# A change to a kernel

A Trainium2 kernel in raw Bass. Each change is traced through the code before it is run; then its result is given, and at the end why.

## The inputs

From the reference program:

~~~python
D_MODEL = 1024
BATCH = 1
SEQ = 1024
DEPTH = 1
DEC_BATCH = 8
DEC_SEQ = 1
PAST_LEN = 4096
PAGE_SIZE = 128
N_GROUPS = 4
W_GRP = D_MODEL // N_GROUPS
HEAD_DIM = 64
H_A = W_GRP // HEAD_DIM
H_C = W_GRP // HEAD_DIM
H_M = 4
HEAD_DIM_M = W_GRP // H_M
G_B = 4
GB_DIM = W_GRP // G_B
CHUNK = 128
QBLK = 128
C_PAIRS = ((128, 1), (512, 4), (2048, 16))
C_WIN = 2048
N_MEM = 256
N_BUCKETS = 32
MAX_DIST = 2048
CONV_W = 3
D_FF = ((8 * D_MODEL // 3 + 127) // 128) * 128
FORGET_BIAS_MEAN = 2.0
EPS = 1e-6
NEG = -1e30
PROJ_WIDTHS = (W_GRP, W_GRP, W_GRP, H_A, W_GRP, W_GRP, W_GRP, W_GRP, W_GRP, W_GRP)
D_IN = sum(PROJ_WIDTHS)
kernel_name = 'hybrid_fox_sgu_dilated_mem_decoder_step'
_drawn_inputs = setup_inputs
def setup_inputs(seed: int = 0) -> dict:
    key = jax.random.key(seed)
    ks = iter(jax.random.split(key, 40))
    def nrm(shape, scale=1.0):
        return scale * jax.random.normal(next(ks), shape, jnp.float32)
    n_pages = PAST_LEN // PAGE_SIZE
    n_used = DEC_BATCH * n_pages
    n_pool = n_used + (n_used + 3) // 4
    cw = min(C_WIN, PAST_LEN)
    page_table = jax.random.permutation(next(ks), n_pool)[:n_used].reshape(DEC_BATCH, n_pages).astype(jnp.int32)
    return {
        'x_prompt': nrm((BATCH, SEQ, D_MODEL)),
        'x_sample': nrm((DEC_BATCH, DEC_SEQ, D_MODEL)),
        'mem_prompt': nrm((BATCH, N_MEM, D_MODEL)),
        'cache_a_k': nrm((DEPTH, n_pool, PAGE_SIZE, H_A, HEAD_DIM)),
        'cache_a_v': nrm((DEPTH, n_pool, PAGE_SIZE, H_A, HEAD_DIM)),
        'cache_a_logf': jax.nn.log_sigmoid(FORGET_BIAS_MEAN + nrm((DEPTH, n_pool, PAGE_SIZE, H_A))),
        'cache_c_k': nrm((DEPTH, DEC_BATCH, cw, H_C, HEAD_DIM)),
        'cache_c_v': nrm((DEPTH, DEC_BATCH, cw, H_C, HEAD_DIM)),
        'cache_mem_k': nrm((DEPTH, DEC_BATCH, N_MEM, H_M, HEAD_DIM_M)),
        'cache_mem_v': nrm((DEPTH, DEC_BATCH, N_MEM, H_M, HEAD_DIM_M)),
        'state_ffn_conv': nrm((DEPTH, DEC_BATCH, CONV_W - 1, 2 * D_FF)),
        'page_table': page_table,
        'norm_mix': 1.0 + nrm((DEPTH, D_MODEL), 0.02),
        'w_in': nrm((DEPTH, D_MODEL, D_IN), D_MODEL ** -0.5),
        'b_forget': FORGET_BIAS_MEAN + nrm((DEPTH, H_A), 0.5),
        'qk_gain': 1.0 + nrm((DEPTH, 6, HEAD_DIM), 0.02),
        'w_spatial': nrm((DEPTH, G_B, CHUNK, CHUNK), CHUNK ** -0.5),
        'b_spatial': 1.0 + nrm((DEPTH, G_B, CHUNK), 0.1),
        'rel_bias': nrm((N_BUCKETS, H_C), 0.1),
        'norm_mem': 1.0 + nrm((DEPTH, D_MODEL), 0.02),
        'w_mem_kv': nrm((DEPTH, D_MODEL, 2 * W_GRP), D_MODEL ** -0.5),
        'norm_out': 1.0 + nrm((DEPTH, D_MODEL), 0.02),
        'w_out': nrm((DEPTH, D_MODEL, D_MODEL), D_MODEL ** -0.5),
        'norm_ffn': 1.0 + nrm((DEPTH, D_MODEL), 0.02),
        'w_up': nrm((DEPTH, D_MODEL, 2 * D_FF), D_MODEL ** -0.5),
        'conv_w': nrm((DEPTH, CONV_W, 2 * D_FF), CONV_W ** -0.5),
        'conv_b': nrm((DEPTH, 2 * D_FF), 0.02),
        'w_down': nrm((DEPTH, D_FF, D_MODEL), D_FF ** -0.5),
    }
def setup_inputs(seed=0):
    import zlib
    import numpy as np
    out = dict(_drawn_inputs(seed))
    spreads = {}
    factors = {'norm_mix': 2.825,
     'norm_mem': 2.837,
     'norm_out': 3.573,
     'norm_ffn': 2.936,
     'conv_b': 5.106}
    for name, (base, spread) in spreads.items():
        noise = np.random.default_rng([zlib.crc32(name.encode()), seed]).standard_normal(out[name].shape)
        drawn = base * np.exp(spread * noise) if base else spread * noise
        out[name] = jnp.asarray(drawn.astype(out[name].dtype))
    for name, factor in factors.items():
        out[name] = (out[name] * factor).astype(out[name].dtype)
    return out
~~~

## The kernel

This version passes the check below. Parts that the changes do not touch are left out, as marked.

~~~python
import math
import numpy as np
import concourse.bass as bass
from concourse import mybir
from concourse.alu_op_type import AluOpType as ALU
from contextlib import ExitStack
P = 128
DM, SEQ, NSAMP, NMEM = 1024, 1024, 8, 256
COLS = NSAMP + SEQ
KC = DM // P
NT = SEQ // P
WG, HD, NH = 256, 64, 4
# ... lines 13 to 15 left out
PAGES, PSZ, NPOOL = 32, 128, 320
# ... lines 17 to 22 left out
ATT, DIL, MEMG = 0, 1, 2
# ... lines 24 to 67 left out
for _n, _w in (("conv", 4 * 2 * FT), ("gain", 4 * KC), ("g", 6 * HD), ("bs", 4), ("bf", 4),
               ("w00", 4), ("b0", 4), ("rb0", 4)):
# ... lines 70 to 72 left out
def build(nc, t):
# ... lines 74 to 78 left out
    with ctx:
# ... lines 80 to 82 left out
        def at(name, shape, dt=f32, off=None):
# ... lines 84 to 170 left out
        qb, o = at("qb", [P, 8, WG], f32, o)
        ring, o = at("ring", [P, 4, 4, WG], f32, o)
# ... lines 173 to 204 left out
        upr.append(at("upr1", [P, 7, 512], f32, o6 - 14336)[0])
# ... lines 206 to 220 left out
        for n, o5 in ((0, Q), (1, Q + 8256), (2, set0), (3, set0 + 8256), (4, Q + 16512), (5, Q + 24768), (6, Q + 33024),
# ... lines 222 to 224 left out
            fh.append((n, h_[:, :], at(f"fl{n}", [P, COLS], f32r, o6)[0][:, :], at(f"fr{n}", [P, COLS], f32, o6)[0][:, :]))
# ... lines 226 to 230 left out
        for n in range(2):
            h_, o6 = at(f"dnh{n}", [P, 1024], f32r, dst2[n])
            dnh.append(h_)
            dnl.append(at(f"dnl{n}", [P, 1024], f32r, o6)[0])
            dnr.append(at(f"dnr{n}", [P, 1024], f32, o6)[0])
# ... lines 236 to 261 left out
        def S(name):
            if name not in sems:
                sems[name] = ctx.enter_context(nc.semaphore(name))
            return sems[name]
# ... lines 266 to 306 left out
        def chunk_turns():
            turns = {u: [] for u in range(-1, NU)}
            for b in range(1, 5):
                for kc in range(KC):
                    turns[UI[(b - 1, kc if kc < 4 else 7)]].append(POS[b] * KC + kc)
# ... lines 312 to 315 left out
        NKP = 48
# ... lines 317 to 322 left out
        acc_, n_ = 0.0, 0
        for u_ in range(NU):
            acc_ += k_room[u_]
            while n_ < NKP and acc_ * NKP >= (n_ + 1) * sum(k_room.values()) * 0.999:
                K_AT[u_].append(n_)
                n_ += 1
        assert n_ == NKP
        BIAS_PART = {units[units.index((0, 5)) + 1 + q]: q for q in range(4)}
        K_ASK = {u: [n + 4 for n in K_AT.get(u - 1, ()) if n + 4 < NKP] for u in range(NU)}
        NKA = NSAMP * PAGES // 4
# ... lines 333 to 336 left out
        def load_pages(sp, pool, seq, group, slot, pages=range(4), dst=ring, sem="ring_ld"):
# ... lines 338 to 342 left out
        def ck_rows(cache, c, b0):
            if c == 0:
                v = cache[0, b0:b0 + 4, 1920:2048]
            elif c == 1:
                v = cache[0, b0:b0 + 4, 1536:1917:4]
            else:
                v = cache[0, b0:b0 + 4, 0:1521:16]
            return v.rearrange("b r h e -> r b (h e)")
        CROWS = [128, 96, 96]
        cm = [(DIL, c, b0) for b0 in (0, 4) for c in range(3)] + [(MEMG, c, b0) for b0 in (0, 4) for c in range(2)]
        NCM = len(cm)
        def cm_load(sp, dst, i, sem, key):
            g, c, b0 = cm[i]
            if g == DIL:
                src = ck_rows(t["cache_c_" + key], c, b0)
                n = CROWS[c]
            else:
                src = t["cache_mem_" + key][0, b0:b0 + 4, c * P:(c + 1) * P].rearrange("b r h e -> r b (h e)")
                n = P
            sp.dma_start(dst[0:n], src).then_inc(sem, 16)
        HEADS = [(ATT, hh) for hh in range(NH)] + [(MEMG, 0), (MEMG, 2)] + [(DIL, hh) for hh in range(NH)]
        PAIR = [0, 0, 1, 1, 2, 3, 4, 4, 5, 5]
        PAIR_GROUP = [ATT, ATT, MEMG, MEMG, DIL, DIL]
# ... lines 366 to 376 left out
        for p in range(FT):
            slotX.append(slotF[p]); slotY.append(slotW[p]); slotW.append(slotX[p]); slotF.append(slotY[p])
# ... lines 379 to 384 left out
        qdil = oN[:, :, WG:2 * WG]
        OCOL = {ATT: 0, DIL: WG, MEMG: 3 * WG}
# ... lines 387 to 391 left out
        def prep_piece(H, s):
            if H + 1 >= len(HEADS):
                return None
            return (PREP_TWO if two(H + 1) else PREP_MEM).get(s)
        def gcol(H, r0):
            return ssx[r0:r0 + HD, 11 + HEADS[H][0]:12 + HEADS[H][0]]
        def nblk(g):
            return qtile(g) + 1 if two(g // NT) else 4
        def qtile(g):
            H, s = divmod(g, NT)
            return s if not two(H) else ALTERNATE[s] if H + 1 < len(HEADS) else NT - 1 - s
        big_to = [0]
        for g_ in range(STEPS):
            big_to.append(big_to[-1] + (nblk(g_) > 4))
        FIRST = {"k0": 4, "k1": 5, "q1": 6, "q0": 7}
        prep_list = [(H, p) for H in range(len(HEADS)) for p in ((PREP_TWO if two(H) else PREP_MEM).values() if H else FIRST)]
        PN = {k: i + 1 for i, k in enumerate(prep_list)}
        NVA = NSAMP * PAGES // 4
        NV = NVA + NCM
        def vset(k):
            if k < NVA:
                return k // 8, k % 8 == 0, k % 8 == 7
            i = k - NVA
            ends = (3, 6, 8, 10)
            n = next(x for x in range(4) if i < ends[x])
            return 8 + n, i in (0, 3, 6, 8), i + 1 == ends[n]
        VA, VM = 28, 40
        M0, C0 = 4 * NT, 6 * NT
        v_step = [4 + k for k in range(VA)] + [M0 + (k - VA) * 16 // (VM - VA) for k in range(VA, VM)] + \
            [C0 + (k - VM) * 25 // (NV - VM) for k in range(VM, NV)]
        for k_ in range(32, NVA):
            v_step[k_] = max(v_step[k_], M0 + 6)
        V_AT = {}
        for k_, g_ in enumerate(v_step):
            V_AT.setdefault(g_, []).append(k_)
        def v_total(k):
            return 16 * (k // 4 + 1)
        def k_total(n):
            return 64 * (n // 4 + 1) if n < NKA else 64 * (NKA // 4) + 16 * ((n - NKA) // 4 + 1)
        SET_END = {}
        for k_ in range(NV):
            if vset(k_)[2]:
                SET_END[v_step[k_]] = SET_END.get(v_step[k_], []) + [(vset(k_)[0], k_)]
        K_STEP = {1 + 2 * i: NKP + i for i in range(NKA - NKP)}
        GMAX = [(0, 0, 16, 7, 256), (0, 16, 32, 1, 0), (1, 0, 32, 1, 0), (2, 0, 32, 1, 0)]
# ... lines 437 to 442 stand in the diff
            sp.dma_start(prm_a[:, :], t["prm"][:, 0:PR["gain"][1]]).then_inc(S("prm_ld"), 16)
            def w_load(q):
                b, kc = divmod(q, KC)
                b -= 1
                src = t["w_in"][0, kc * P:(kc + 1) * P, BLK[b][0]:BLK[b][0] + WID[b]] if b >= 0 else \
                    t["w_mem"][0, kc * P:(kc + 1) * P, :]
                if q >= 4:
                    sp.wait_ge(S("w_split"), q - 3)
                sp.dma_start(wst[:, q % 4, 0:WID[b]], src).then_inc(S(f"stage_ld{q % 4}"), 16)
            def x_load(i):
                c, w, kc, _ = xwhere(i)
                if i >= 7:
                    sp.wait_ge(S("x_split"), i - 6)
                    sp.wait_ge(S("x_sq"), i - 6)
                sp.dma_start(xslot(i), t["memT"][:, kc, :] if i < 8 else t["xT"][:, kc, c]).then_inc(xsem(i), 16)
            for kc in range(2 * KC):
                x_load(kc)
                w_load(kc)
            sp.dma_start(scr_r[0:4, :], t["cmask"]).then_inc(S("rdram"), 16)
            for i in range(2 * KC, 3 * KC):
                x_load(i)
                if i == 2 * KC + 5:
                    sp.wait_ge(S("rtab"), 3)
                    sp.dma_start(scr_r[4:8, :], rtab[:, :]).then_inc(S("rdram"), 16)
            for q in range(2 * KC, 2 * KC + 4):
                w_load(q)
            def outputs(k):
                b, tt = k
                n = prompt_no[k]
                z = zo[:, n % 4, :]
                r = slice(tt * P, (tt + 1) * P)
                so = S(f"zo_out{n % 4}")
                if b == 2:
                    sp.wait_ge(S("ob_ready"), tt + 1)
                    sp.dma_start(scr_b[r, :], ob[:, tt % 2, :]).then_inc(S(f"ob_out{tt % 2}"), 16)
                    return
                if b in NORM:
                    sp.wait_ge(S("zo_dve"), NI[k] + 1)
                if b in COPY:
                    sp.wait_ge(S("act_z"), UI[k] + 1)
# ... lines 483 to 487 left out
            def qk_load(hp):
                grp, par = PAIR_GROUP[hp], hp % 2
                nk = 2 if grp == MEMG else NT
                qd, kd = (qst0, kst0) if hp == 0 else (qst[:, par], kst[:, par])
                sp.dma_start(qd[:, :, :], pair(scr_q[grp], hp % 2)).then_inc(S(f"qk_ld{par}"), 16)
                sp.dma_start(kd[:, 0:nk, :], pair((o_ka, o_kc, o_mk)[grp], hp % 2)).then_inc(S(f"qk_ld{par}"), 16)
# ... lines 494 to 497 left out
            def k_load(n):
                sp.wait_ge(S("k_used"), n - 3)
                if n < NKA:
                    load_pages(sp, kpool, n // 8, n % 8, n % 4)
                else:
                    cm_load(sp, ring[:, n % 4], n - NKA, S(f"ring_ld{n % 4}"), "k")
            for u, k in enumerate(units):
# ... lines 505 to 526 left out
                if k == (0, 4):
# ... lines 528 to 530 left out
                    sp.dma_start(qb[:, :, :], bass.AP(scr_qs.tensor, scr_qs[0].offset, [[0, P], [1, 8 * WG]]))\
                        .then_inc(S("qb_ld"), 16)
# ... lines 533 to 536 left out
                if k in ((4, 6), (4, 7)):
                    k_load(NKP + k[1] - 6)
# ... lines 539 to 545 left out
            def v_load(hp):
                grp, par = PAIR_GROUP[hp], hp % 2
                nk = 2 if grp == MEMG else NT
                c = (hp % 2) * P
                src = (o_va, o_vc, o_mv)[grp][:, c:c + 2 * HD].rearrange("(t p) e -> p t e", p=P)
                sp.dma_start(vst[:, par, 0:nk, 1:1 + 2 * HD], src).then_inc(S(f"v_ld{par}"), 16)
# ... lines 552 to 555 left out
            k_load(NKP + 2)
# ... lines 557 to 560 left out
            k_load(NKP + 3)
            for g in range(STEPS):
                H, s = divmod(g, NT)
                if g - 2 in K_STEP:
                    k_load(K_STEP[g - 2] + 4)
# ... lines 566 to 572 left out
                if g == 29:
                    sp.wait_ge(S("qs_dram"), 48)
                    sp.dma_start(qdil, bass.AP(scr_qs.tensor, scr_qs[1].offset, [[0, P], [WG, 8], [1, WG]])).then_inc(S("qb_ld"), 16)
# ... lines 576 to 586 left out
                if g == 33:
                    sp.wait_ge(S("k_used"), NKA)
                    sp.wait_ge(S("qb_ld"), 32)
                    sp.dma_start(qb[:, :, :], bass.AP(scr_qs.tensor, scr_qs[2].offset, [[0, P], [1, 8 * WG]])).then_inc(S("qb_ld"), 16)
                if g - 1 in CMK_AT and CMK_AT[g - 1] + 4 < NCM:
                    k_load(NKA + 4 + CMK_AT[g - 1])
# ... lines 593 to 604 left out
            sp.wait_ge(S("k_used"), NKA + NCM)
# ... lines 606 to 725 left out
        class PassTargets:
            def __init__(self, eng):
                self.eng, self.cur = eng, {}
            def wait(self, name, c):
                if c > self.cur.get(name, 0):
                    self.cur[name] = c
                    self.eng.wait_ge(S(name), c)
# ... lines 733 to 744 left out
        def OBANK(x, r):
            b0 = (0, 2, 6, 0, 3, 6, 3, 6, 6)[x]
            v = ps[:, b0:b0 + 2, 0:4 * r]
# ... lines 748 to 753 left out
        def U3(par):
            return ps[:, 3 * par:3 * par + 3, 0:CH]
# ... lines 756 to 758 left out
        def _(pe):
# ... lines 760 to 891 left out
            def qk(g):
# ... lines 893 to 898 left out
                if s == 0:
                    T_.wait("p_lo", PN[(H, "q1" if two(H) else "q0")])
                    if HEADS[H][0] == ATT:
                        T_.wait(f"c_ld{H % 2}", 16 * (H // 2 + 1))
                        T_.wait("q_ones", H % 2 + 1)
                    else:
                        T_.wait("q_ones", H % 2 + 3)
# ... lines 906 to 918 left out
                else:
                    q_ = qhl if s < 4 else q1c
                    for a in range(2):
                        q0, c = a * 512 + (s % 4) * P, a * NMEM
                        out = ps[:, bank_, c:c + NMEM]
                        pe.matmul(out, q_[:, p, q0:q0 + P], khh[:, p, c:c + NMEM], start=True, stop=False)
                        i = pe.matmul(out, q_[0:HD + 2, p, q0:q0 + P], klc[:, p, c:c + NMEM], start=False, stop=True)
# ... lines 926 to 955 left out
            def v_sum(k):
# ... lines 957 to 962 left out
                for q in range(4):
                    if k < NVA:
                        e_, v = sA[:, k // 8, 4 * (k % 8) + q, :], vring[:, k % 4, q, :]
                    else:
                        grp, c, b0 = cm[k - NVA]
                        nk = CROWS[c] if grp == DIL else P
                        e_, v = (sC if grp == DIL else sM)[0:nk, c, b0 + q, :], vring[0:nk, k % 4, q, :]
# ... lines 970 to 973 left out
            pe.wait_ge(S("q_ones"), 1)
# ... lines 975 to 991 left out
            for g in range(STEPS + 3):
# ... lines 993 to 1000 left out
                mine = V_AT.get(g, ())
# ... lines 1002 to 1017 left out
                if g in TURN_MAX:
                    i = TURN_MAX[g]
                    grp, a, b, bank_, c0 = GMAX[i]
                    T_.wait("pm", i + 1)
                    T_.wait("s_nm", g)
                    pe.transpose(ps[0:b - a, bank_, c0:c0 + P], small[:, grp, a:b], ident).then_inc(S("mx_pe"), 1)
                if g in SEND_MAX:
                    i = SEND_MAX[g]
                    grp, a, b, bank_, c0 = GMAX[i]
# ... lines 1027 to 1032 left out
            def product(par, lhs_hi, lhs_lo, rhs_hi, rhs_lo, nk, before=None):
                for n in range(nk):
# ... lines 1035 to 1038 left out
                    for ch in range(3):
                        out = ps[:, 3 * par + ch, 0:CH]
# ... lines 1041 to 1043 left out
                        i = pe.matmul(out, lhs_lo(kc), rhs_hi(kc)[:, cs], start=False, stop=(n == nk - 1))
# ... lines 1045 to 1173 left out
        def _(act):
# ... lines 1175 to 1362 left out
            for g in range(STEPS + 4):
                for n, k in SET_END.get(g - 1, ()):
# ... lines 1365 to 1576 left out
        def _(dve):
            chain = [0]
            def link(ins):
                chain[0] += 1
                ins.then_inc(S("dve_chain"), 1)
                dve.wait_ge(S("dve_chain"), chain[0])
# ... lines 1583 to 1588 left out
            def tables():
                for s in (0, 2, 4):
                    link(dve.tensor_scalar(gq[:, s, :], gq[:, s, :], QSCALE, None, ALU.mult))
# ... lines 1592 to 1614 left out
            def x_lo(i):
                dve.wait_ge(S("x_hi"), i + 1)
                c, w, kc, g = xwhere(i)
                dve.scalar_tensor_tensor(out=hlo[:, kc, c], in0=xslot(i), scalar=gain[:, g, kc:kc + 1],
                                         in1=hhi[:, kc, c].bitcast(f32), op0=ALU.mult, op1=ALU.subtract)\
# ... lines 1620 to 1629 left out
            def second_half():
# ... lines 1631 to 1637 left out
                link(dve.tensor_tensor_scan(lscan[:, :], lmask[:, :], flat, 0.0, ALU.mult, ALU.add))
                sc = lscan[:, :].rearrange("p (s g) -> p s g", g=PAGES)
                dve.tensor_tensor(lmask[:, :].rearrange("p (s g) -> p s g", g=PAGES),
                                  sc[:, :, PAGES - 1:PAGES].broadcast_to([P, 2 * NH * P // PAGES, PAGES]), sc, ALU.subtract)\
# ... lines 1642 to 1644 left out
                for i in range(4):
                    link(dve.tensor_scalar(gtab[32 * i:32 * i + 32, 0, :], ptab[32 * i:32 * i + 32, i::4], PSZ // 4, None, ALU.mult))
                dve.tensor_tensor(gtab[:, 0, :], gtab[:, 0, :], gtab[:, 1, :], ALU.add).then_inc(S("g_rows"), 1)
            multiplied = {}
            def k_mul(n):
                kv = ring[:, n % 4]
                dve.tensor_tensor(kv, kv, qb[:, n // 8:n // 8 + 1, :].broadcast_to([P, 4, WG]), ALU.mult).then_inc(S("dve_chain"), 1)
                chain[0] += 1
                multiplied[n] = chain[0]
            def k_sum(n):
                kv = ring[:, n % 4]
                out = sA[:, n // 8, 4 * (n % 8):4 * (n % 8) + 4, :]
                dve.tensor_reduce(out=out, in_=kv.rearrange("p g (h e) -> p (g h) e", e=HD), axis=AX.X, op=ALU.add)\
# ... lines 1658 to 1666 left out
            def finish_norm(k):
# ... lines 1668 to 1676 left out
                dve.scalar_tensor_tensor(out=dst.rearrange("p (h e) -> p h e", e=HD), in0=z, scalar=rsx[0:r, xi(k):xi(k) + 1],
                                         in1=rsn[0:r, i % 2, 0:nh].unsqueeze(2).broadcast_to([r, nh, HD]),
                                         op0=ALU.mult, op1=ALU.mult).then_inc(S("dve_z"), 1)
                dve.wait_ge(S("dve_z"), DI[k] + 1)
                gained = [a for a in range(nh // NH) if k[1] == "S" or g0 + a in (1, 3, 5)]
                for a in gained:
                    w = dst[:, a * WG:(a + 1) * WG].rearrange("p (h e) -> p h e", e=HD)
                    m = dve.tensor_tensor(w, w, gq[0:r, g0 + a:g0 + a + 1, :].broadcast_to([r, NH, HD]), ALU.mult)
# ... lines 1685 to 1691 left out
            def forget(k):
# ... lines 1693 to 1699 left out
                dve.scalar_tensor_tensor(out=out, in0=zview(k)[:, WG:WG + NH], scalar=rsx[0:r, xi(k):xi(k) + 1],
                                         in1=pv("bf", r), op0=ALU.mult, op1=ALU.add).then_inc(S("dve_z"), 1)
            def gate(tt):
# ... lines 1703 to 1706 left out
                for g in range(NH):
                    c = slice(g * HD, (g + 1) * HD)
                    m = dve.scalar_tensor_tensor(out=ob[:, tt % 2, c], in0=ps[:, 4 + tt % 2, c],
                                                 scalar=pv("bs")[:, g:g + 1], in1=zo[:, prompt_no[k] % 4, c],
                                                 op0=ALU.add, op1=ALU.mult)
# ... lines 1712 to 1716 left out
            def new_key(g):
# ... lines 1718 to 1720 left out
                link(dve.tensor_tensor(prod8[:, 0, :], zs[:, qo:qo + WG], zs[:, ko:ko + WG], ALU.mult))
                link(dve.tensor_reduce(out=sn, in_=prod8[:, 0, :].rearrange("p (h e) -> p h e", e=HD), axis=AX.X,
                                       op=ALU.add))
                if g == 0:
                    link(dve.tensor_tensor(sn, sn, lf[0:8, 32:36], ALU.subtract))
                else:
                    link(dve.scalar_tensor_tensor(out=sn, in0=pv("rb0", 8), scalar=float(np.float32(math.log(3.0))),
                                                  in1=sn, op0=ALU.add, op1=ALU.add))
                d = small[0:8, g, 96:128].rearrange("p (b h) -> p b h", b=8)
                link(dve.tensor_tensor(d, sn.unsqueeze(1).broadcast_to([8, 8, NH]),
                                       cv("dm", 8).rearrange("p (b h) -> p b h", b=8), ALU.add))
            def maxima(g, lo_, hi_):
                c = slice(NH * lo_, NH * hi_)
                pm = small[:, g, c].rearrange("p (b h) -> p b h", h=NH)
                link(dve.tensor_reduce(out=pm, in_=gview(g)[:, lo_:hi_], axis=AX.X, op=ALU.max))
                if g < 2:
                    d = small[0:8, g, 96 + NH * lo_:96 + NH * hi_]
                    link(dve.tensor_tensor(small[0:8, g, c], small[0:8, g, c], d, ALU.max))
                dve.sem_inc(S("pm"), 1)
            def column_max(i):
                grp, a, b, bank_, c0 = GMAX[i]
                T_.wait("mx_pe", 2 * i + 1)
                link(dve.tensor_reduce(out=mx[0:b - a], in_=ps[0:b - a, bank_, c0:c0 + P], axis=AX.X, op=ALU.max))
                dve.tensor_scalar(mxb[0:b - a, :], ones[0:b - a, :], mx[0:b - a], None, ALU.mult).then_inc(S("mx"), 1)
            def max_copy(i):
                grp, a, b, bank_, c0 = GMAX[i]
                T_.wait("mx_pe", 2 * i + 2)
                dve.tensor_copy(small[:, grp, 64 + a:64 + b], ps[:, bank_, c0 + P:c0 + P + b - a]).then_inc(S("gmax"), 1)
            def subtract_a(half):
                T_.wait("gmax", half + 1)
                mb = small[:, 0, 64:96].rearrange("p (b h) -> p b h", b=8)
                for b in range(4 * half, 4 * half + 4):
                    i = dve.tensor_tensor(sA[:, b], sA[:, b], mb[:, b:b + 1, :].broadcast_to([P, PAGES, NH]), ALU.subtract)
                i.then_inc(S("sub"), 1)
            def subtract_cm(g):
# ... lines 1756 to 1760 left out
                dve.tensor_tensor(v, v, m.unsqueeze(1).broadcast_to([P, nc_, 32]), ALU.subtract).then_inc(S("sub"), 1)
            def new_weight(g):
                t3 = small[0:8, g, 96:128]
                link(dve.tensor_tensor(t3, small[0:8, g, 64:96], cv("e8", 8), ALU.mult))
                link(dve.tensor_reduce(out=small[0:8, g, 132:136], in_=t3.rearrange("p (b h) -> p h b", b=8), axis=AX.X,
# ... lines 1766 to 1772 left out
            def forget_bias(half):
# ... lines 1774 to 1777 left out
                link(dve.tensor_tensor(v, v, biasA[:, :, 32 * half:32 * half + 32, :].rearrange("p r g h -> p g r h"), ALU.add))
# ... lines 1779 to 1784 left out
            for u, k in enumerate(units):
# ... lines 1786 to 1789 left out
                def granule(n):
                    dve.wait_ge(S("qb_ld"), 16)
                    dve.wait_ge(S(f"ring_ld{n % 4}"), k_total(n))
                    k_mul(n)
                    dve.wait_ge(S("dve_chain"), multiplied[n])
# ... lines 1795 to 1815 left out
                if k == (1, NT - 1):
                    dve.wait_ge(S("dve_z"), DI[k] + 1)
                    dve.scalar_tensor_tensor(out=fb[:, :], in0=fa[:, :], scalar=-1.0, in1=fa[:, :], op0=ALU.mult,
                                             op1=ALU.min).then_inc(S("forget"), 1)
                if k == (2, "S"):
# ... lines 1821 to 1824 left out
                    dve.tensor_tensor_scan(npre[:, :], cv("rs"), lf[:, 0:32], 0.0, ALU.mult, ALU.subtract)\
# ... lines 1826 to 1844 left out
            def lo(H, piece):
                T_.wait("p_hi", PN[(H, piece)])
                i, p = int(piece[1]), H % 2
                if not two(H):
                    for a in range(2):
                        r0 = a * HD
                        if piece[0] == "q":
                            q_, c = q1c if i else qhl, slice(a * 512, (a + 1) * 512)
                            m = dve.scalar_tensor_tensor(out=q_[HD:P, p, c], in0=ps[r0:r0 + HD, 3, 0:512], scalar=gcol(H, r0),
                                                         in1=q_[0:HD, p, c].bitcast(f32), op0=ALU.mult, op1=ALU.subtract)
# ... lines 1855 to 1861 left out
                if piece[0] == "q":
                    m = dve.scalar_tensor_tensor(out=qhl[HD:P, p, c], in0=ps[r0:r0 + HD, 3 if H else FIRST[piece], 0:512],
                                                 scalar=gcol(H, r0), in1=qhl[0:HD, p, c].bitcast(f32),
                                                 op0=ALU.mult, op1=ALU.subtract)
# ... lines 1866 to 1883 left out
            def score(g):
                H, s = divmod(g, NT)
                grp, hh = HEADS[H]
                W = P * nblk(g)
                T_.wait("s_qk", g + 1)
                if two(H):
                    if grp == ATT:
                        T_.wait("toeA_ld", 16)
                        bias_ = toeA[:, 0:W][:, ::-1]
                    else:
                        T_.wait(f"toeC_ld{hh % 2}", 16 * (hh // 2 + 1))
                        bias_ = toeC[:, hh % 2, 0:W][:, ::-1]
                    if g >= 2:
                        T_.wait("s_tpa", g - 1)
                        T_.wait("s_tpb", big_to[g - 1])
                    dve.tensor_tensor_reduce(out=lg[:, g % 2, 0:W], in0=SBANK(g % 2)[:, 0:W], in1=bias_, scale=-1.0,
                                             scalar=3.0e38, op0=ALU.add, op1=ALU.min, accum_out=nm[:, g % 2, 0:1])\
                        .then_inc(S("s_nm"), 1)
                else:
                    T_.wait("s_exp", g - 1)
                    dve.tensor_reduce(out=nm[:, g % 2, 1:3], in_=SBANK(g % 2)[:, 0:W].rearrange("p (a c) -> p a c", a=2), axis=AX.X,
                                      op=ALU.max, negate=True).then_inc(S("s_nm"), 1)
            def evb(g):
                nb = nblk(g)
                if nb > 4:
                    T_.wait("s_tpb", big_to[g + 1])
                    T_.wait("s_pv", g - 1)
                    dve.tensor_copy(pts[:, g % 2, 4:nb, :].rearrange("p b c -> p (b c)"),
                                    ps[:, 5, 0:(nb - 4) * P]).then_inc(S("s_evb"), 1)
            def out(g):
                grp, hh = HEADS[g // NT]
                T_.wait("s_pv", g + 1)
                col = OCOL[grp] + hh * HD
                if two(g // NT):
                    one, o0 = ((0, 1), (HD, 0))[(g // NT) % 2]
                    dve.reciprocal(rc[:, g % 2, 0:1], ps[:, 6, one:one + 1]).then_inc(S("dve_chain"), 1)
                    chain[0] += 1
                    T_.wait("dve_chain", chain[0])
                    dve.tensor_scalar(oN[:, qtile(g), col:col + HD], ps[:, 6, o0:o0 + HD], rc[:, g % 2, 0:1],
                                      None, ALU.mult).then_inc(S("s_o"), 1)
                else:
                    z = ps[:, 6, 1:1 + 2 * HD].rearrange("p (a e) -> p a e", a=2)
                    dve.reciprocal(rc[:, g % 2, :], ps[:, 6, 0:2 * HD + 2:2 * HD + 1]).then_inc(S("dve_chain"), 1)
                    chain[0] += 1
# ... lines 1928 to 1940 stand in the diff
            def dil_bias():
                T_.wait("k_used", NKA + 6)
                for c in range(3):
                    nk = CROWS[c]
                    m = dve.tensor_tensor(sC[0:nk, c], sC[0:nk, c], bsamp[0:nk, c:c + 1, :].broadcast_to([nk, 8, NH]),
                                          ALU.add)
                link(m)
            def w_out(d):
                dve.wait_ge(S(f"wgt_ld{d % 2}"), 16 * (d // 2 + 1))
                g = gain[:, 2, :].unsqueeze(2).broadcast_to([P, KC, P])
                dve.tensor_tensor(wost(d)[:, :, :], wost(d)[:, :, :], g, ALU.mult).then_inc(S("wo_gain"), 1)
            def w_out_lo(d):
                dve.wait_ge(S("wo_hi"), d + 1)
                dve.tensor_tensor(wolo[:, d % 2], wost(d)[:, :, :], woh(d).bitcast(f32), ALU.subtract)\
                    .then_inc(S("wo_split"), 1)
            def scale_early(tt):
                T_.wait("rs_o", 2)
                dve.tensor_scalar(oN[:, tt, 0:WG], oN[:, tt, 0:WG], rso[:, tt:tt + 1], None, ALU.mult)
                v = oN[:, tt, 2 * WG:4 * WG].rearrange("p (g c) -> p g c", g=2)
                dve.tensor_tensor(v, v, rso[:, 8 + tt:24 + tt:8].unsqueeze(2).broadcast_to([P, 2, WG]), ALU.mult)
            def scale_last(x):
                tt = XT[x]
                T_.wait("rs_o", 3 if x < 2 else 4 if x < 5 else 5)
                dve.tensor_scalar(oN[:, tt, WG:2 * WG], oN[:, tt, WG:2 * WG], rso[:, 24 + tt:25 + tt], None, ALU.mult)\
                    .then_inc(S("o_scaled"), 1)
            u_, v_ = zs[:, BLK[2][0]:BLK[2][0] + WG], zs[:, BLK[2][0] + WG:BLK[2][0] + 2 * WG]
            def by_head(ap):
                return ap.rearrange("p (h e) -> p h e", e=HD)
            def bc(ap):
                return ap.unsqueeze(2).broadcast_to([8, NH, HD])
            def sample_gate():
                link(dve.tensor_tensor(by_head(prod8[:, 1, :]), by_head(v_), bc(pv("w00", 8)), ALU.mult))
                link(dve.tensor_tensor(by_head(prod8[:, 1, :]), by_head(prod8[:, 1, :]), bc(pv("b0", 8)), ALU.add))
                dve.tensor_tensor(oS[:, 2, :], prod8[:, 1, :], u_, ALU.mult).then_inc(S("oS"), 1)
                dve.wait_ge(S("oS"), 1)
            def sample_out(g):
                dve.wait_ge(S("acc_ld"), 16 * 12)
                if g == 0:
                    link(dve.tensor_tensor(acc8[:, 0:2], acc8[:, 0:2], acc8[:, 2:4], ALU.add))
                    link(dve.tensor_tensor(acc8[:, 0], acc8[:, 0], acc8[:, 1], ALU.add))
                    dve.wait_ge(S("en_act"), 2)
                    dve.wait_ge(S("den_cp"), 1)
                acc = (acc8[:, 0] if g == 0 else accx[:, g - 1]).rearrange("p h e -> p (h e)")
                pos, vv = ((0, zs[:, 512:768]), (1, zs[:, BLK[4][0]:BLK[4][0] + WG]), (3, None))[g]
                den, en = small[0:8, g, 148:152], small[0:8, g, 136:140]
                dd, rd = small[0:8, g, 140:144], small[0:8, g, 144:148]
                if g < 2:
                    link(dve.tensor_tensor(dd, den, en, ALU.add))
                    link(dve.reciprocal(rd, dd))
                    link(dve.tensor_tensor(by_head(prod8[:, 0, :]), by_head(vv), bc(en), ALU.mult))
                    link(dve.tensor_tensor(prod8[:, 0, :], prod8[:, 0, :], acc, ALU.add))
                    dve.tensor_tensor(by_head(oS[:, pos, :]), by_head(prod8[:, 0, :]), bc(rd), ALU.mult)\
                        .then_inc(S("oS"), 1)
                    dve.wait_ge(S("oS"), g + 2)
                else:
                    link(dve.reciprocal(rd, den))
                    dve.tensor_tensor(by_head(oS[:, pos, :]), by_head(acc), bc(rd), ALU.mult).then_inc(S("oS"), 1)
            def turn_lo(x):
                r = NSAMP if XT[x] == "S" else P
                dve.wait_ge(S("o_hi"), x + 1)
                dve.tensor_tensor(ocols(hlo, x), OBANK(x, r), ocols(hhi, x).bitcast(f32), ALU.subtract).then_inc(S("o_lo"), 1)
            for g in range(STEPS + 3):
                H, s = divmod(g, NT)
                if 0 <= g - 2 < STEPS:
                    evb(g - 2)
                if g < STEPS:
                    score(g)
# ... lines 2008 to 2020 stand in the diff
                if g in TURN_MAX:
                    column_max(TURN_MAX[g])
                if g in SEND_MAX:
                    max_copy(SEND_MAX[g])
                if g == 2:
                    subtract_a(0)
                if g == 32:
                    forget_bias(1)
                    maxima(0, 4, 8)
                if g == 35:
# ... lines 2031 to 2037 stand in the diff
                    maxima(1, 0, 8)
                if g == 56:
                    T_.wait("k_used", NKA + NCM)
                    maxima(2, 0, 8)
                if g == 48:
                    subtract_cm(1)
                    new_weight(1)
                if g == 60:
                    subtract_cm(2)
                if g == 54:
                    key_sums(0)
                if g == 55:
                    key_sums(1)
                if g == 63:
                    key_sums(2)
                if g in (56, 57):
                    w_out(g - 56)
                if g == 59:
                    sample_gate()
                if 68 <= g < 76:
                    scale_early(g - 68)
                if g == STEPS - 3:
                    T_.wait("samp_pe", 1)
                    dve.tensor_copy(small[0:8, :, 148:152], ps[0:8, 7, 0:24].rearrange("p (g h) -> p g h", h=8)[:, :, 0:NH])\
                        .then_inc(S("den_cp"), 1)
                if g == 75:
                    T_.wait("s_pv", 8 * NT)
                    w_out_lo(0)
                if g == STEPS - 2:
                    for x in range(2):
                        scale_last(x)
                if STEPS < g:
                    turn_lo(g - STEPS - 1)
            for x in range(2, 5):
                scale_last(x)
            dve.wait_ge(S("s_nm"), STEPS)
            dve.wait_ge(S("s_pv"), STEPS)
            w_out_lo(1)
            for x in range(5, 8):
# ... lines 2077 to 2086 left out
            dve.tensor_tensor(oS[:, :, :], oS[:, :, :], rso[0:8, 32:36].unsqueeze(2).broadcast_to([8, 4, WG]), ALU.mult)\
# ... lines 2088 to 2093 left out
            def add_x(d):
# ... lines 2095 to 2103 left out
                else:
                    b0 = 5 if d == KC - 1 else 3 * (d % 2)
                    m = dve.tensor_tensor(c3(e), ps[:, b0:b0 + 3, 0:CH], c3(e), ALU.add)
# ... lines 2107 to 2136 left out
            def w_vector(p):
# ... lines 2138 to 2140 left out
                dve.scalar_tensor_tensor(out=raw(S2_), in0=raw(S1_), scalar=-1.0, in1=raw(A11_), op0=ALU.mult,
# ... lines 2142 to 2148 left out
            def bt(a):
                return a.unsqueeze(2).broadcast_to([P, 2 * FT, NSAMP])
            def sample_base():
                tmp = u10[:, :, 10:18]
                dve.wait_ge(S("mid_ld"), 96)
                link(dve.tensor_tensor(sbase[:, :, :], stT[:, :, 0, :], bt(conv[:, 0, :]), ALU.mult))
                link(dve.tensor_tensor(tmp, stT[:, :, 1, :], bt(conv[:, 1, :]), ALU.mult))
                link(dve.tensor_tensor(sbase[:, :, :], sbase[:, :, :], tmp, ALU.add))
                link(dve.tensor_tensor(sbase[:, :, :], sbase[:, :, :], bt(conv[:, 3, :]), ALU.add))
                link(dve.tensor_copy(u10[:, :, 10:18], stT[:, :, 1, :]))
# ... lines 2159 to 2214 left out
            def c22_scale(p):
# ... lines 2216 to 2218 left out
                dve.scalar_tensor_tensor(out=ug[:, half2], in0=ug[:, half2], scalar=-1.0, in1=rstd_bc[:, half2],
                                         op0=ALU.mult, op1=ALU.mult)
            def c21(p):
                dve.wait_ge(S("p_done"), p_no["P4", p])
                dve.scalar_tensor_tensor(out=c2(ug[:, half1]), in0=slot2(slotX[p]), scalar=-1.0, in1=c2(rstd_bc[:, half1]),
                                         op0=ALU.mult, op1=ALU.mult).then_inc(S("c_sum"), 1)
            def c12(p):
# ... lines 2226 to 2229 left out
                dve.tensor_tensor(ua[:, :], ua[:, :], rstd_bc[:, :], ALU.mult).then_inc(S("c_sum"), 1)
            def sample(p, u, v, ft, n):
                dve.scalar_tensor_tensor(out=v[:, 0:NSAMP], in0=u[:, 0:NSAMP], scalar=conv[:, 2, ft:ft + 1],
                                         in1=sbase[:, ft, :], op0=ALU.mult, op1=ALU.add).then_inc(S("tap"), 1)
            def taps(p, u, v, ft, n):
                dve.wait_ge(S("aff"), 2 * p + n)
                dve.scalar_tensor_tensor(out=v[:, NSAMP + 1:COLS], in0=u[:, NSAMP:COLS - 1], scalar=conv[:, 1, ft:ft + 1],
                                         in1=v[:, NSAMP + 1:COLS], op0=ALU.mult, op1=ALU.add).then_inc(S("tap"), 1)
                dve.wait_ge(S("tap"), 6 * p + 1 + 2 * n)
                dve.scalar_tensor_tensor(out=v[:, NSAMP + 2:COLS], in0=u[:, NSAMP:COLS - 2], scalar=conv[:, 0, ft:ft + 1],
                                         in1=v[:, NSAMP + 2:COLS], op0=ALU.mult, op1=ALU.add).then_inc(S("tap"), 1)
            def gated(p):
                dve.wait_ge(S("silu"), p + 1)
                dve.wait_ge(S("tap"), 6 * p + 6)
                dve.tensor_tensor(va[:, :], va[:, :], vg[:, :], ALU.mult).then_inc(S("gated"), 1)
# ... lines 2245 to 2330 left out
        def _(pool):
            pool.memset(nhalf[:, :], -0.5).then_inc(S("pool_chain"), 1)
            chain = [1]
            def inverse_rms(out, src, width, done, value):
                r = src.shape[0]
                n = src.shape[1]
                pool.tensor_scalar(out, src, 1.0 / width, EPS, ALU.mult, ALU.add).then_inc(S("pool_chain"), 1)
# ... lines 2338 to 2348 left out
                pool.tensor_tensor(sacx[:, c], sacx[:, c], (sqt0 if i % 2 else sqt1)[:, 0:w], ALU.add).then_inc(S("x_acc"), 1)
            for i in range(KC):
                x_add(i)
            pool.wait_ge(S("st_cp"), 1)
            inverse_rms(rsx[:, 9:11], ssx[:, 9:11], DM, "rs_row", 1)
            pool.wait_ge(S("const_ld"), 96)
            for i in range(2):
                pool.indirect_dma_start(out=lfp[:, i, :], out_offset=None, in_=lfpool,
                                        in_offset=bass.IndirectOffsetOnAxis(ap=pidx[:, i:i + 1], axis=0))\
                    .then_inc(S("lfp_ld"), 16)
            pool.affine_select(out=wsT[:, :, :], in_=wsT[:, :, :], compare_op=ALU.is_ge, fill=0.0, base=0,
                               pattern=[[0, NH], [1, P]], channel_multiplier=-1).then_inc(S("ws_mask"), 2)
            for i in range(KC, 2 * KC):
                x_add(i)
            for u, k in enumerate(units):
                if k == (0, "S"):
                    pool.wait_ge(S("st_cp"), 2)
                    inverse_rms(rsx[:, 0:4], ssx[:, 0:4], DM, "rs_row", 2)
                    for i in range(2 * KC, 3 * KC):
                        x_add(i)
                if k == (0, 3):
                    pool.wait_ge(S("st_cp"), 3)
                    inverse_rms(rsx[:, 4:9], ssx[:, 4:9], DM, "rs_row", 3)
                if k == units[NU - 1]:
                    pool.wait_ge(S("rs_norm"), len(norm_units) - 1)
                    pool.wait_ge(S("z_done"), NU)
                    pool.memset(q1c[HD:HD + 2, 0, :].bitcast(f32), 1.0).then_inc(S("q_ones"), 1)
                    pool.wait_ge(S("q_ones"), 1)
                if k in NI:
                    i, r, nh = NI[k], rows(k), NORM[k[0]][1]
                    pool.wait_ge(S("ss_dve"), i + 1)
                    if i >= 2:
                        pool.wait_ge(S("zo_dve"), i - 1)
                    inverse_rms(rsn[0:r, i % 2, 0:nh], ssn[0:r, i % 2, 0:nh], HD, "rs_norm", i + 1)
            def v_load(k):
                if k >= 4:
                    pool.wait_ge(S("v_used"), k - 3)
                if k < NVA:
                    pool.indirect_dma_start(out=vring[:, k % 4].rearrange("p r c -> p (r c)"), out_offset=None, in_=vrows,
                                            in_offset=bass.IndirectOffsetOnAxis(ap=gtab[:, 0, k:k + 1], axis=0))\
# ... lines 2389 to 2394 stand in the diff
            pool.wait_ge(S("q_ones"), 2)
            pool.wait_ge(S("g_rows"), 1)
            for k in range(NV):
                if k == 54:
                    pool.wait_ge(S("o_sq"), 16)
                    inverse_rms(rso[:, 0:16], sso[:, 0:16], WG, "rs_o", 1)
                if k == 62:
                    pool.wait_ge(S("o_sq"), 24)
                    inverse_rms(rso[:, 16:24], sso[:, 16:24], WG, "rs_o", 2)
                if k in (26, 33):
# ... lines 2405 to 2410 stand in the diff
                inverse_rms(rso[:, 24 + a:24 + b], sso[:, 24 + a:24 + b], WG, "rs_o", n)
            pool.wait_ge(S("o_sq"), 36)
            inverse_rms(rso[0:8, 32:36], sso[0:8, 32:36], WG, "rs_o", 4)
            def add_sums(p):
                raw = upr[p % 2]
                pool.wait_ge(S("s_raw"), 16 * (p + 1))
                pool.wait_ge(S("w_raw"), 48 * (p + 1))
                if p == 1:
                    pool.wait_ge(S("mv_lo"), 18)
                pool.tensor_tensor(raw[:, S1_, :], raw[:, S3_, :], raw[:, A22_, :], ALU.add).then_inc(S("s_sum"), 1)
                pool.wait_ge(S("s_sum"), 2 * p + 1)
                pool.tensor_tensor(raw[:, S3_, :], raw[:, S3_, :], raw[:, A11_, :], ALU.add).then_inc(S("s_sum"), 1)
            for p in range(FT):
                add_sums(p)
            for d in range(KC):
                if d:
                    pool.wait_ge(S("x2_add"), KC + d)
                    pool.dma_start(t["o_yT"][:, d - 1, :], yst[:, :]).then_inc(S("y_out"), 16)
                    pool.wait_ge(S("y_out"), 16 * d)
                else:
                    pool.wait_ge(S("x2_st"), 16 * KC)
                    pool.wait_ge(S("out"), 48)
                pool.dma_start(yst[:, :], scr_x2[d]).then_inc(S("y_ld"), 16)
def kernel(x_prompt, x_sample, mem_prompt, cache_a_k, cache_a_v, cache_a_logf, cache_c_k, cache_c_v,
           cache_mem_k, cache_mem_v, state_ffn_conv, page_table, norm_mix, w_in, b_forget, qk_gain,
           w_spatial, b_spatial, rel_bias, norm_mem, w_mem_kv, norm_out, w_out, norm_ffn, w_up,
           conv_w, conv_b, w_down):
    import concourse.bacc as bacc
    from concourse.bass_utils import run_bass_kernel_spmd as run
    a = lambda x: np.asarray(x)
    xp, xs, mem = a(x_prompt)[0], a(x_sample)[:, 0], a(mem_prompt)[0]
    fmaj = lambda x: x.T.reshape(KC, P, -1).transpose(1, 0, 2)
    vec = lambda v: a(v).reshape(-1, P).T
    order = [0, 1, 4, 5, 2, 3, 6, 7]
    state = a(state_ffn_conv)[0].reshape(NSAMP, 2, 2 * FT, P).transpose(3, 2, 1, 0)
    wide = lambda v: np.broadcast_to(a(v).reshape(1, -1), (P, a(v).size))
    cw, cb = a(conv_w)[0], a(conv_b)[0]
    prm = np.concatenate([
        vec(cw[0]), vec(cw[1]), vec(cw[2]), vec(cb),
# ... lines 2450 to 2464 left out
    arrays.update(host_constants())
# ... lines 2466 to 2469 left out
    for name, x in arrays.items():
# ... lines 2471 to 2473 left out
    for name, shape in outs.items():
# ... lines 2475 to 2489 left out
~~~

## The check

Each version is built for the chip and then run in the instruction-level simulator with its race detector on. The run must end, and the outputs must be finite and agree with the reference within bounds. A version can fail by a data race, a semaphore race, a deadlock, NaN or inf, wrong values, a read of memory that it has not written, or a refusal by the build. The simulator fills memory that was never written with NaN and refuses most reads of bytes that still belong to an earlier tile.

## Change 1, to the kernel above

~~~diff
--- before.py
+++ after.py
@@ -437,6 +437,11 @@
         TURN_MAX = {1: 0, 33: 1, 46: 2, 57: 3}
         SEND_MAX = {2: 0, 34: 1, 47: 2, 59: 3}
         CMK_AT = {35 + 2 * i + (2 if i >= 6 else 0): i for i in range(NCM)}
+        MUL_STEP = {n: g_ for g_, n in K_STEP.items()}
+        MUL_STEP.update({NKA + i_: g_ for g_, i_ in CMK_AT.items()})
+        MUL_BEFORE = {}
+        for n_, g_ in MUL_STEP.items():
+            MUL_BEFORE.setdefault(next((k_ for k_ in range(4, NV) if v_step[k_ - 4] >= g_), NV), []).append(n_)
         block = ctx.enter_context(nc.Block())
         @block.sync
         def _(sp):
@@ -1928,13 +1933,11 @@
                     T_.wait("dve_chain", chain[0])
                     dve.tensor_tensor(oN[:, qtile(g), col:col + 2 * HD].rearrange("p (a e) -> p a e", a=2), z,
                                       rc[:, g % 2, :].unsqueeze(2).broadcast_to([P, 2, HD]), ALU.mult).then_inc(S("s_o"), 1)
-            def cm_dot(i):
+            def cm_sum(i):
                 grp, c, b0 = cm[i]
                 nk = CROWS[c] if grp == DIL else P
                 kv = ring[0:nk, i % 4]
-                T_.wait("qb_ld", 32 if grp == DIL else 48)
-                T_.wait(f"ring_ld{i % 4}", k_total(NKA + i))
-                link(dve.tensor_tensor(kv, kv, (qdil if grp == DIL else qb)[0:nk, b0:b0 + 4, :], ALU.mult))
+                T_.wait("k_mult", NKA - NKP + i + 1)
                 dst = (sC if grp == DIL else sM)[0:nk, c, b0:b0 + 4, :]
                 dve.tensor_reduce(out=dst, in_=kv.rearrange("p b (h e) -> p (b h) e", e=HD), axis=AX.X, op=ALU.add)\
                     .then_inc(S("k_used"), 1)
@@ -2008,13 +2011,9 @@
                 piece = prep_piece(*divmod(g - 1, NT)) if g else None
                 if piece:
                     lo((g - 1) // NT + 1, piece)
-                if g in K_STEP:
-                    n = K_STEP[g]
-                    T_.wait(f"ring_ld{n % 4}", k_total(n))
-                    k_mul(n)
                 if g - 1 in K_STEP:
                     n = K_STEP[g - 1]
-                    T_.wait("dve_chain", multiplied[n])
+                    T_.wait("k_mult", n - NKP + 1)
                     k_sum(n)
                 if g >= 3:
                     out(g - 3)
@@ -2031,7 +2030,7 @@
                     subtract_a(1)
                     new_weight(0)
                 if g in CMK_AT:
-                    cm_dot(CMK_AT[g])
+                    cm_sum(CMK_AT[g])
                 if g == 45:
                     dil_bias()
                     new_key(1)
@@ -2389,6 +2388,17 @@
                         .then_inc(S(f"vr_ld{k % 4}"), 16)
                 else:
                     cm_load(pool, vring[:, k % 4], k - NVA, S(f"vr_ld{k % 4}"), "v")
+            def key_product(n):
+                if n < NKA:
+                    q_ = qb[:, n // 8:n // 8 + 1, :].broadcast_to([P, 4, WG])
+                    pool.wait_ge(S("qb_ld"), 16)
+                else:
+                    grp, c, b0 = cm[n - NKA]
+                    q_ = (qdil if grp == DIL else qb)[:, b0:b0 + 4, :]
+                    pool.wait_ge(S("qb_ld"), 32 if grp == DIL else 48)
+                pool.wait_ge(S(f"ring_ld{n % 4}"), k_total(n))
+                pool.tensor_tensor(ring[:, n % 4], ring[:, n % 4], q_, ALU.mult).then_inc(S("k_mult"), 1)
+                pool.wait_ge(S("k_mult"), n - NKP + 1)
             pool.wait_ge(S("rs_norm"), len(norm_units))
             pool.wait_ge(S("q_ones"), 1)
             pool.memset(q1c[HD:HD + 2, 1, :].bitcast(f32), 1.0).then_inc(S("q_ones"), 1)
@@ -2405,6 +2415,9 @@
                     par = int(k == 33)
                     pool.wait_ge(S("s_qk"), 8 * (3 + par))
                     pool.memset(klc[HD:HD + 2, par, :].bitcast(f32), 0.0).then_inc(S("q_ones"), 1)
+                    pool.wait_ge(S("q_ones"), 3 + par)
+                for n in MUL_BEFORE.get(k, ()):
+                    key_product(n)
                 v_load(k)
             for n, a, b in ((26, 6, 8), (29, 3, 6), (32, 0, 3)):
                 pool.wait_ge(S("o_sq"), n)
~~~

### Trace

1. The diff, in order.
- Tables: `MUL_STEP` maps a granule to its DVE step, and `MUL_BEFORE` maps a Pool index k to granules.
- `cm_dot` becomes `cm_sum`: the multiply and the waits on `qb_ld` and `ring_ld` go, and a wait on the new semaphore `k_mult` comes.
- Step loop: `k_mul(n)` with its `ring_ld` wait goes, and `k_sum` waits on `k_mult` in place of `dve_chain`.
- `cm_dot` call renamed.
- Pool gains `key_product`: it reads `qb` or `qdil`, reads and writes `ring`, waits on `qb_ld` and `ring_ld`, and increments `k_mult`.
- Pool loop: a wait on `q_ones` at k = 26 and 33, and products before `v_load(k)`.

2. Constants. NKA = 8*32/4 = 64, NKP = 48, NCM = 6+4 = 10, NVA = 64, NV = 74. `K_STEP` puts n = 48..63 at steps 1, 3, ..., 31. `CMK_AT` puts i = 0..5 at 35, 37, ..., 45 and i = 6..9 at 49, 51, 53, 55. `v_step`: k = 0..27 gives 4..31; k = 28..31 gives 32, 33, 34, 36; k = 32, 33 give 38; k = 34..39 give 40, 41, 42, 44, 45, 46; from 40 on it is 48 + (k-40)*25//34.

3. `MUL_BEFORE` by hand, first k with `v_step[k-4] >= g`. n = 48 (g=1) and n = 49 (g=3) both give k = 4. n = 50 (g=5) needs v_step[1] = 5, so k = 5. From there k = g, up to n = 63 at k = 31. For cm: i=0 (35) gives k=35; i=1 (37) 36; i=2 (39) 38; i=3 (41) 39; i=4 (43) 41; i=5 (45) 42; i=6 (49) 46; i=7 (51) 49; i=8 (53) 51; i=9 (55) 54. None falls to the default NV, which the loop would skip. The order of n is ascending, so `k_mult` reaches n-47 exactly at product n: 1 for 48, 16 for 63, 17 for cm 0, 26 for cm 9. `cm_sum` waits for `NKA - NKP + i + 1` = 17+i. The values agree.

4. Can the Pool be held by something that needs the waiting DVE step? First trips: k = 0..3 have no `v_used` wait; before k=4 come products 48 and 49. Loads 48 and 49 are issued at units (4,6) and (4,7). DVE step 2 waits `k_mult` 1. The Pool prelude wants `rs_norm`, `q_ones` 2 and `g_rows`, none of which names an attention step. Load 52 is issued at SP step 3 behind `k_used` 49, the sum of step 2. Product 49 needs no `k_used` beyond what its own load needed. No cycle in the first trips.

5. Middle trip: n = 60 (g=25), k=25. Before it, `v_load(24)` waited `v_used` 21, that is `v_sum(20)` at PE step 24; DVE needs the product at step 26. At k=26 the Pool waits `s_qk` 24, scores through g=23, already behind. At k=33 it waits `s_qk` 32, scores through g=31; the next product is at k=35 for DVE step 35. Both are earlier than their consumers.

6. The cm trips have less slack. i=0: `v_load(34)` needs `v_sum(30)`, PE step 34, wanted at DVE 35. i=2: `v_load(37)` needs `v_sum(33)`, PE step 38, wanted at DVE 39; that sum needs the second half of the A weights, from `subtract_a(1)` at DVE 35. i=5: `v_sum(37)`, PE 44, DVE 45. i=6: `v_sum(41)`, PE 48, DVE 49. i=7: `v_sum(44)`, PE 50, DVE 51. i=9: `v_sum(49)`, PE 54, DVE 55. Always one PE step behind the DVE step, which is what the table's `>= g_` guarantees, since v_step[k-5] < g. A PE step g-1 waiting on DVE step g would be needed for a cycle; the printed turns wait on `pm` and `s_nm` of earlier DVE steps. The remaining PE order is in left-out lines.

7. At k=54 the Pool first waits `o_sq` 16, then makes product 73, wanted by DVE step 55. Does ACT reach 16 without DVE step 55's later part? `o_sq` is incremented in left-out lines. The passing code bounds it: `v_load(54)` follows the same wait, and `v_sum(54)` is at step 48 + 14*25//34 = 58, so 16 arrives before PE step 58. The gap of three steps is not closed by a printed line. The width 0:16 of `sso` covers ATT (`out` finished at DVE 34) and the gate's columns, both produced long before step 55. The data is available early; only the ACT placement is unseen. This remains a residual risk, not a finding.

8. Ring reuse. Does the next load overwrite a slot under the Pool? `k_load(n)` waits `k_used` n-3, the reduce of n-4, and that reduce waited `k_mult` for n-4. Product then waits `ring_ld` at `k_total`: for n=63, 64*16 = 1024; for n=64, 1024+16. One load per slot is in flight, so the count has one meaning, and it is the full multiple of 16 that the Trainium skill's DMA page requires.

9. Partial rows. `cm_load` fills 96 rows for DIL c = 1, 2, yet the product covers all 128 of `ring[:, n % 4]`. Are rows 96..127 unwritten? i=1 uses slot 1, last holding granule 61, whose page load and product filled 128 rows. i=5 uses slot 1 again: rows hold a product of products, finite. Slot 2 likewise for i=2 (after 62). For c=1 with b0=4, i=4 uses slot 0, loaded 128 rows by i=0. The reduce reads `ring[0:nk]`, so the stale results go nowhere. The earlier reduce over rows 96..127 is ordered by `k_used`, the SP's load and `ring_ld`. No NaN and no race.

10. Queries. `qb` is rewritten at SP step 33 after `k_used` 64, hence after product 63. The Pool's `qb_ld` 16 for 62 and 63 may overlap the second DMA at step 29, but 16 was already reached: that SP step follows `k_used` waits from sums whose products passed it. MEMG waits 48, and the third DMA follows `qb_ld` 32. `qdil` lies in `oN` columns WG:2WG; the first DIL `out` is at DVE step 51, while `cm_sum(5)` at 45 waited `k_mult` 22, after the last `qdil` read and after its DMA. The removed DVE wait on `qb_ld` is thus carried through the Pool.

11. Legality and the Pool cores. All three operands are fp32 in SBUF, shape [128, 4, 256], with a zero step of `q_` on the axis of size 4 for n < 64. GpSimd reaches SBUF but not PSUM, and none is used. The in-place product stays in each core's partitions, and a wait on `k_mult` follows each.

12. `q_ones` waits 3 and 4 follow the Pool's own third and fourth increments, so they are met. Removing `multiplied[n]` in the steps leaves `chain[0]` unchanged by it, and `granule` still uses it for n < 48. `out` keeps a `dve_chain` wait each step. `dil_bias` waits `k_used` 70, which `cm_sum(5)` at step 45 supplies, before the call in that step.

13. Weighing. No race, count error or unwritten read follows from the printed lines. The riskiest new access is the Pool's write of `ring` beside the DVE reduce and the SP load; `T_.wait("k_mult", ...)` together with `sp.wait_ge(S("k_used"), n - 3)` closes it. The leftover doubt is a deadlock through `o_sq` at k=54 or through an unseen PE wait. The forecast is a pass.

Verdict before the run: it passes the check (chance of passing: 80 in 100).

### Result

The version passed the check. It also gave the right result on a Trainium2 chip.

## Why change 1 passed

A near version failed with a data race:

~~~text
RaceCondition: Serialization hazard (Pool instruction with Q7 core 4 writing SBUF partitions 64-79 then Pool instruction with Q7 core 0 writing SBUF partitions 64-79): the earlier instruction is Pool instruction #134 and engine Pool is only synchronized with Pool instructions through #128 when the current instruction issues; two Q7 cores both reading, or both writing, the same 16 SBUF partitions at the same time can corrupt data and hang the Pool engine (seen on trn2 hardware). Make the Pool engine wait for the earlier instruction's completion before it issues the current one.
Earlier instruction:
[cut]
~~~

From that version to this one:

~~~diff
--- before.py
+++ after.py
@@ -2399,4 +2399,5 @@
                 pool.wait_ge(S(f"ring_ld{n % 4}"), k_total(n))
                 pool.tensor_tensor(ring[:, n % 4], ring[:, n % 4], q_, ALU.mult).then_inc(S("k_mult"), 1)
+                pool.wait_ge(S("k_mult"), n - NKP + 1)
             pool.wait_ge(S("rs_norm"), len(norm_units))
             pool.wait_ge(S("q_ones"), 1)
@@ -2415,4 +2416,5 @@
                     pool.wait_ge(S("s_qk"), 8 * (3 + par))
                     pool.memset(klc[HD:HD + 2, par, :].bitcast(f32), 0.0).then_inc(S("q_ones"), 1)
+                    pool.wait_ge(S("q_ones"), 3 + par)
                 for n in MUL_BEFORE.get(k, ()):
                     key_product(n)
~~~

The easiest place to break is the Pool queue around `pool.memset(klc[HD:HD + 2, par, :].bitcast(f32), 0.0)`. That operand starts at partition 64, so its Q7 core 0 writes 64-79. The new `pool.tensor_tensor(ring[:, n % 4], ring[:, n % 4], q_, ALU.mult)` starts at 0, so its core 4 writes those same partitions.

The message states the rule: two cores both reading, or both writing, the same 16 partitions need a wait for the earlier instruction's completion. The GPSIMD page agrees that consecutive Pool instructions are no barrier between cores.

The message gives core 4 first, then core 0. That fits a product followed by the memset, likely product 60 before `v_load(25)` and the memset at k = 26; the pair is not named. `pool.wait_ge(S("k_mult"), n - NKP + 1)` removes it. `pool.wait_ge(S("q_ones"), 3 + par)` guards the reverse order, the memset at k = 26 and then product 61 at k = 27. The near version lacked both waits; a version lacking only one was not run.

In the earlier passing kernel only DMA loads stood near these memsets in the printed Pool loop. Otherwise `k_mult` counts match the sums (1 to 26), and slot reuse stays behind `k_used`.

The trace in hindsight. The forecast was right. Steps 3 to 6, 8 and 10 closed placement, deadlock, slot reuse and the query rewrites, with numbers that recount correctly. Step 11 notes that a wait on `k_mult` follows each product, but only says that the product stays in each core's partitions. Step 12 finds the `q_ones` waits satisfiable without asking what they prevent. The memset's start at partition 64 against the product's start at 0 is never examined, so the real risk was closed by citing the right line for an incomplete reason. Steps 6 and 7 rested on left-out PE and ACT lines; the pass settles their deadlock doubt for the runs made.

To carry over. When compute instructions are added to the Pool queue beside others whose operands start at a different partition, map each operand's Q7 cores from its own start and require a completion wait wherever different cores meet the same 16 partitions, in both orders.
